# Two-layer hybrid attention decoder with dense and mixture-of-experts feed-forward blocks

A Trainium2 kernel in raw Bass, and a series of changes to it. Each change is traced through the code, then its result is given.

The kernel keeps 256 tokens of width 1024 in SBUF as two tiles of 128 partitions and runs two decoder layers, the first followed by a dense feed-forward block and the second by a mixture of experts. Each engine has its own instruction stream, and named semaphores with running counts order the streams; `link` additionally makes an engine wait for its own previous instruction. The Scalar engine makes the high parts of the operands and the Vector engine the low parts, and the Tensor engine multiplies them as three products into eight PSUM banks. Each of the four phases ends in `layer_norm`: the Vector engine computes the statistics, the Pool engine raises the variance to the power -0.5, the Scalar engine scales `ycat` in `normalise`, and the Vector engine applies the gain and bias rows into `x_sb`. The expert loop runs with `Fori` on the engines, and the result is stored tile by tile once `x_ln` reaches 7 and 8.

## The inputs

The reference program's inputs, by name, type and shape:

~~~text
x: float32 [1, 256, 1024]
c: float32 [1, 1024]
w_in: float32 [2, 1024, 2776]
w_a2: float32 [2, 16, 256]
b_a: float32 [2, 256]
gla_norm_g: float32 [2, 128]
w_out: float32 [2, 1024, 1024]
w_mod: float32 [2, 1024, 6144]
b_mod: float32 [2, 6144]
ln_g: float32 [2, 2, 1024]
ln_b: float32 [2, 2, 1024]
ffn_w_gate: float32 [1, 1024, 2816]
ffn_w_up: float32 [1, 1024, 2816]
ffn_w_down: float32 [1, 2816, 1024]
w_router: float32 [1, 1024, 8]
b_router: float32 [1, 8]
moe_w_gate: float32 [1, 8, 1024, 2816]
moe_w_up: float32 [1, 8, 1024, 2816]
moe_w_down: float32 [1, 8, 2816, 1024]
~~~

## The kernel

This version passes the check below. Parts that the changes do not touch are left out, as marked.

~~~python
from contextlib import ExitStack
import concourse.bass as bass
from concourse import mybir
F32 = mybir.dt.float32
F32R = mybir.dt.float32r
I32 = mybir.dt.int32
ALU = mybir.AluOpType
ACT = mybir.ActivationFunctionType
AX = mybir.AxisListType
P = 128
D = 1024
KT = D // P
T = 256
TT = T // P
DEPTH = 2
A_HEADS = 8
TOPK = min(256, T // 4)
B_HEADS = 4
B_DV = 128
RANK = 16
D_FF = 2816
FC = 256
STEPS = D_FF // FC
NE = 8
GATHER_AT = (7, 9)
UNITC = 256
ALPHA = (2 * DEPTH) ** 0.25
EPS = 1e-5
NEG = -1.0e30
FILL = -1.0e38
TAKEN = -3.0e38
SQ = 64 ** -0.5
BLK = 32
NBLK = P // BLK
AQ, AK, AV, IQ, IK, IW, BQ, BK, BV, BG, BA = 0, 512, 576, 640, 1152, 1216, 1224, 1480, 1736, 2248, 2760
U_IQ0, U_IQ1, U_IKW, U_AQ0, U_AQ1, U_AKV, U_BQ, U_BK, U_BA, U_BV0, U_BV1, U_BG0, U_BG1 = range(13)
W_IN_UNITS = [(IQ, 256), (IQ + 256, 256), (IK, 72), (AQ, 256), (AQ + 256, 256), (AK, 128), (BQ, 256),
              (BK, 256), (BA, RANK), (BV, 256), (BV + 256, 256), (BG, 256), (BG + 256, 256)]
NIN = len(W_IN_UNITS)
NU = NIN + D // UNITC
MOD_ROWS = [(l, a, k) for l in range(DEPTH) for a in range(0 if l else 2, 6) for k in range(KT)]
ROWS_L0 = 4 * KT
ROWS_AT_UNIT = {1: 3, 2: 3, 3: 3, 4: 3, 5: 4, 10: 3, 11: 3, 12: 3, 13: 3, 14: 4}
ROWS_STEP = 4
MOD_AT_STEP = {2 * a + 1: a for a in range(5)}
HEAD_GROUPS = [(0, range(0, 4), 128), (0, range(4, 8), 128)] + [(1, range(2 * g, 2 * g + 2), 256) for g in range(4)]
NG = len(HEAD_GROUPS)
def hybrid_decoder(nc, x, c, w_in, w_a2, b_a, gla_norm_g, w_out, w_mod, b_mod, ln_g, ln_b,
# ... lines 49 to 51 left out
    with ctx:
        top = [16640]
        def place(name, shape, dt=F32, at=None):
            size = 4
            for n in shape[1:]:
                size *= n
            size = (size + 31) // 32 * 32
            if at is None:
                at = top[0]
                top[0] += size
            return nc.alloc_sbuf_tensor_at(name, shape, dt, offset=at)
        def sem(name):
            return ctx.enter_context(nc.semaphore(name))
# ... lines 65 to 87 left out
        rev8 = place("rev8", [P, NE])
        half_neg = place("half_neg", [P, 8])
        stage = place("stage", [P, P])
        cols = place("cols", [P, P])
        modT = place("modT", [P, DEPTH * 48])
        c_act = place("c_act", [P, KT])
        stats = place("stats", [P, TT, 2, 6])
        mv = place("mv", [P, TT, 2])
        veps = place("veps", [P, TT])
        rstd = place("rstd", [P, TT])
        shift_n = place("shift_n", [P, TT])
        iw = place("iw", [P, TT, 8])
        top8 = place("top8", [P, 8])
        nmax = place("nmax", [P, TT, A_HEADS])
        rsum = place("rsum", [P, TT, A_HEADS])
        rinv = place("rinv", [P, TT, A_HEADS])
        ssq = place("ssq", [P, TT, B_HEADS])
        rms = place("rms", [P, TT, B_HEADS])
        gnorm = place("gnorm", [P, B_DV])
        nb127 = place("nb127", [P, 2])
        wr = place("wr", [P, KT, NE])
        br_row = place("br_row", [P, NE])
# ... lines 110 to 183 left out
        def half(tokens, i):
            return tokens[:, 4 * i:4 * i + 4, :].rearrange("p a b -> p (a b)").rearrange("p (k n) -> p k n", k=KT)
        xgH = [half(hT_H, i) for i in range(2)]
        xgL = [half(hT_L, i) for i in range(2)]
        gate3_row = mod_acc[1]
        bank = [ctx.enter_context(nc.psum_tensor(f"bank{i}", [P, 512], F32)) for i in range(8)]
        s = {}
        for name in """const x_ld stage_ld small_ld rows_ld wa2_ld pads stageT cols_rd cact mod_sum row_rd mod_ps modT x_ln xT_ps hfull hT_H hT_L
            gdiag g_ps g_row wH wL proj evac idx_ps relu idxacc dve_chain act_chain pool_chain z_ps az decay bcum
            qe ke kx_e kfac_rd gla_in at_ps at_sb at_msk o_ps ssq rms lg_ps lg_sb nmax pexp rinv pt_ps pt_sb pv_ps ycat
            yT_ps yT_H yT_L mv rstd x_n stored
            f_guH f_guL f_gu f_silu f_hid f_t f_tH f_tL f_dH f_dL f_d
            rt_ps lg8 expd sel rank_ps npass rdiag r_ps xmod xsplit xsplitL zeros G xg_ps xg_H xg_L
            m_guH m_guL m_gu m_silu m_hid m_t m_tH m_tL m_dH m_dL m_d m_st m_S m_sc m_acc m_yH m_yL m_end""".split():
            s[name] = sem("s_" + name)
        mod_ld = [sem(f"s_mod_ld{i}") for i in range(KT)]
        row_ld = [sem(f"s_row_ld{i}") for i in range(4)]
# ... lines 201 to 204 left out
        def unit_rows(u):
            n = sum(ROWS_AT_UNIT[v] for v in ROWS_AT_UNIT if v < u)
            return range(n, n + ROWS_AT_UNIT.get(u, 0))
        def step_rows(q):
            n = ROWS_L0 + ROWS_STEP * (q + 1)
            return range(n, n + ROWS_STEP)
        def mm3(out_ap, aH, aL, bH, bL, first, last):
            nc.tensor.matmul(out_ap, aH, bH, start=first, stop=False)
            nc.tensor.matmul(out_ap, aH, bL, start=False, stop=False)
            return nc.tensor.matmul(out_ap, aL, bH, start=False, stop=last)
# ... lines 215 to 222 left out
        def _(sp):
# ... lines 224 to 251 left out
            def dense_gu(q):
                if q == 0:
                    sp.wait_ge(s["wL"], NU)
                elif q == 1:
                    sp.wait_ge(s["yT_L"], 4)
                else:
                    sp.wait_ge(s["f_guL"], 2 * (q - 1))
# ... lines 259 to 273 left out
            sp.wait_ge(s["wL"], 2 * NU)
            sp.wait_ge(s["yT_L"], 8)
            def load_gate_up(e, st, slot, rows_split=None):
                f = slice(st * FC, (st + 1) * FC)
# ... lines 278 to 281 left out
            def load_down(e, st, slot):
                sp.dma_start(raw_d[slot][:], md[e, st * FC:(st + 1) * FC, :].rearrange("(k p) f -> p k f", p=P))\
                    .then_inc(m_ld["d"][slot], 16)
# ... lines 285 to 309 left out
            for t in range(TT):
                sp.wait_ge(s["x_ln"], 7 + t)
                sp.dma_start(out[0, t * P:(t + 1) * P, :], x_sb[:, t, :]).then_inc(s["stored"], 16)
            sp.wait_ge(s["stored"], 16 * TT)
        @block.gpsimd
        def _(pool):
            n = [0]
            def link(ins):
                n[0] += 1
                ins.then_inc(s["pool_chain"], 1)
                pool.wait_ge(s["pool_chain"], n[0])
# ... lines 321 to 341 left out
            pool.iota(rev8[:], pattern=[[-1, NE]], base=NE, channel_multiplier=0, allow_small_or_imprecise_dtypes=True)
            pool.memset(half_neg[:], -0.5).then_inc(s["const"], 1)
            def load_rows(ph):
                l, k = ph // 2, ph % 2
                pool.dma_start(lng_row[:], ln_g[l, k:k + 1, :].broadcast_to([P, D])).then_inc(s["rows_ld"], 16)
                pool.dma_start(lnb_row[:], ln_b[l, k:k + 1, :].broadcast_to([P, D])).then_inc(s["rows_ld"], 16)
            def norm_power(ph):
                for t in range(TT):
                    pool.wait_ge(s["mv"], ph * TT + t + 1)
                    link(pool.tensor_scalar(veps[:, t:t + 1], mv[:, t, 1:2], EPS, None, ALU.add))
                    link(pool.tensor_tensor(rstd[:, t:t + 1], veps[:, t:t + 1], half_neg[:, 0:1], ALU.pow))
                    pool.tensor_scalar(shift_n[:, t:t + 1], mv[:, t, 0:1], rstd[:, t:t + 1], -1.0, ALU.mult, ALU.mult)\
                        .then_inc(s["rstd"], 1)
            for l in range(DEPTH):
                if l:
                    pool.wait_ge(s["x_ln"], 4 * l)
                else:
                    pool.wait_ge(s["mod_sum"], 1)
# ... lines 360 to 366 left out
                for t in range(TT):
                    pool.wait_ge(s["ssq"], l * TT + t + 1)
                    link(pool.tensor_scalar(rms[:, t, :], ssq[:, t, :], 1.0 / B_DV, EPS, ALU.mult, ALU.add))
                    pool.tensor_tensor(rms[:, t, :], rms[:, t, :], half_neg[:, 4:8], ALU.pow).then_inc(s["rms"], 1)
                norm_power(2 * l)
                pool.wait_ge(s["x_ln"], 4 * l + 2)
                if l == 0:
                    load_rows(1)
# ... lines 375 to 381 left out
        def moe_act_down(act, q, it2):
            act.wait_ge(m_ld["d"][q % 2], it2 * (16 * STEPS) + 16 * ((q + 1) // 2 + 1))
            for j in range(2):
                act.wait_ge(s["m_d"], it2 * (4 * STEPS) + (2 * q + j + 3))
                nc.scalar.activation(d_H[:, j, :], raw_d[q % 2][:, j, :], ACT.Copy).then_inc(s["m_dH"], 1)
            act.wait_ge(s["m_t"], it2 * (2 * STEPS) + (q + 3))
            act.wait_ge(s["m_d"], it2 * (4 * STEPS) + (2 * q + 4))
            nc.scalar.activation(hidT_H[:, 0], bank[4][:, 0:256].rearrange("p (a t) -> p a t", a=2), ACT.Copy).then_inc(s["m_tH"], 1)
        @block.scalar
        def _(act):
            A = nc.scalar.activation
            n = [0]
            def link(ins):
                n[0] += 1
                ins.then_inc(s["act_chain"], 1)
                act.wait_ge(s["act_chain"], n[0])
            act.wait_ge(s["cols_rd"], 1)
            A(c_act[:], cols[:, 96:104], ACT.Silu).then_inc(s["cact"], 1)
            def conv_unit(l, u):
                act.wait_ge(w_ld[u % 2], 16 * (l * (9 if u % 2 == 0 else 8) + u // 2 + 1))
                if u >= 2:
                    act.wait_ge(s["proj"], l * NU + u - 1)
                elif l:
                    act.wait_ge(s["f_gu"], 2 * STEPS)
                dst, src = gu_H0[:, :, (u % 2) * 256:(u % 2) * 256 + 256], wraw[u % 2]
                if u in (U_IKW, U_AKV):
                    w = W_IN_UNITS[u][1] - 64
                    A(dst[:, :, 0:128].rearrange("p k (r c) -> p k r c", r=2),
                      src[:, :, 0:64].unsqueeze(2).broadcast_to([P, KT, 2, 64]), ACT.Copy)
                    A(dst[:, :, 128:128 + w], src[:, :, 64:64 + w], ACT.Copy).then_inc(s["wH"], 1)
                else:
                    w = unit_src(l, u)[1]
                    A(dst[:, :, 0:w], src[:, :, 0:w], ACT.Copy).then_inc(s["wH"], 1)
            def evacuate(l, u):
                b = bank[4 + u % 4]
                act.wait_ge(s["proj"], l * NU + u + 1)
                two = b[:].rearrange("p (a t) -> p a t", a=2)
                if u in (U_IQ0, U_IQ1):
                    last = A(iqT[:, 2 * u:2 * u + 2, :], two, ACT.Copy, scale=SQ)
                elif u in (U_AQ0, U_AQ1):
                    v = u - U_AQ0
                    last = A(aqT[:, 2 * v:2 * v + 2, :], two, ACT.Copy, scale=SQ)
                elif u in (U_IKW, U_AKV):
                    act.wait_ge(s["pads"], l + 1)
                    dst = ikP if u == U_IKW else akP
                    A(dst[0:64, 0, :], b[0:64, 0:T], ACT.Copy)
                    last = A(dst[64:128, 1, :], b[64:128, 0:T], ACT.Copy)
                    if u == U_IKW:
                        last = A(iw[:], b[:, T:T + 16].rearrange("p (t h) -> p t h", t=2), ACT.Copy, scale=8 ** -0.5)
                    else:
                        last = A(av[:], b[:, T:T + 128].rearrange("p (t h) -> p t h", t=2), ACT.Copy)
                elif u == U_BQ:
                    last = A(bqT[:], two, ACT.Copy, scale=SQ)
                elif u == U_BK:
                    last = A(bkT[:], two, ACT.Copy)
                elif u == U_BA:
                    last = A(baT[0:RANK, :], b[0:RANK, 0:T], ACT.Copy)
                elif u in (U_BV0, U_BV1):
                    v = u - U_BV0
                    last = A(bv[:, :, v * 256:v * 256 + 256], two, ACT.Copy)
                else:
                    v = u - U_BG0
                    last = A(sbg[:, :, v * 256:v * 256 + 256], two, ACT.Silu)
                last.then_inc(s["evac"], 1)
            def high_of_tokens(ph):
                for h in range(2):
                    act.wait_ge(s["hfull"], ph * KT + 4 * h + 4)
                    A(hT_H[:, 4 * h:4 * h + 4, :], hfull[:, 4 * h:4 * h + 4, :], ACT.Copy).then_inc(s["hT_H"], 1)
            def gate_row(ph, base=4, row=g_row):
                for h in range(2):
                    act.wait_ge(s["g_ps"], 2 * ph + h + 1)
                    A(row[:, h * 512:h * 512 + 512], bank[base + h][:], ACT.Copy).then_inc(s["g_row"], 1)
            def normalise(ph):
                for t in range(TT):
                    act.wait_ge(s["rstd"], TT * ph + t + 1)
                    A(ycat[:, t, :], ycat[:, t, :], ACT.Identity, scale=rstd[:, t:t + 1], bias=shift_n[:, t:t + 1])\
                        .then_inc(s["x_n"], 1)
            def mixer(l):
                conv_unit(l, 0)
                conv_unit(l, 1)
                if l:
                    normalise(2 * l - 1)
                high_of_tokens(2 * l)
                for u in range(NIN):
                    evacuate(l, u)
                    conv_unit(l, u + 2)
                    if u == U_IKW:
                        for k in range(NG):
                            act.wait_ge(s["idx_ps"], l * NG + k + 1)
                            if k >= 2:
                                act.wait_ge(s["idxacc"], l * NG + k - 1)
                            A(relu[k % 2][:], bank[k % 4][:], ACT.Relu).then_inc(s["relu"], 1)
                    if u == U_BV0:
                        act.wait_ge(s["z_ps"], l + 1)
                        for pr in range(2):
                            last = A(dec0[:, pr, :], bank[0][:, pr * T:(pr + 1) * T], ACT.Abs,
                                     bias=cols[:, 104 + 2 * l + pr:105 + 2 * l + pr])
                        link(last)
                        link(A(dec0[:], dec0[:], ACT.Exp, scale=-1.0))
                        A(dec0[:], dec0[:], ACT.Ln, bias=1.0).then_inc(s["az"], 1)
                    if u == U_BV1:
                        act.wait_ge(s["decay"], l + 1)
                        A(dec0[:], dec0[:], ACT.Exp).then_inc(s["qe"], 1)
                        for pr in range(2):
                            A(kx[:, pr, :], bT[:, pr, 0:P], ACT.Exp, scale=-1.0, bias=bT[:, pr, P - 1:P])
                            A(dec1[:, pr, 0:P], bT[:, pr, P:T], ACT.Exp, bias=nb127[:, pr:pr + 1]).then_inc(s["kx_e"], 1)
                        for pr in range(2):
                            act.wait_ge(s["kfac_rd"], 2 * l + pr + 1)
                            A(kfac[:, pr], kfac[:, pr], ACT.Exp).then_inc(s["ke"], 1)
                act.wait_ge(s["at_ps"], 3 * l + 3)
                A(at_sb[:, 2, :], bank[2][:], ACT.Copy).then_inc(s["at_sb"], 1)
                for t in range(TT):
                    act.wait_ge(s["o_ps"], l * TT + t + 1)
                    ob = bank[3] if t == 0 else bank[0]
                    for h in range(B_HEADS):
                        last = A(relu[t][:, h * B_DV:(h + 1) * B_DV], ob[:, h * B_DV:(h + 1) * B_DV], ACT.Square,
                                 accum_out=ssq[:, t, h:h + 1])
                    last.then_inc(s["ssq"], 1)
                for t in range(TT):
                    act.wait_ge(s["nmax"], l * TT + t + 1)
                    for h in range(A_HEADS):
                        last = A(prob[t][:, h, :], prob[t][:, h, :], ACT.Exp, bias=nmax[:, t, h:h + 1],
                                 accum_out=rsum[:, t, h:h + 1])
                    last.then_inc(s["pexp"], 1)
                    for g in range(2) if t == 0 else range(2, NG):
                        act.wait_ge(s["pt_ps"], l * NG + g + 1)
                        dst = pT0[:, 4 * g:4 * g + 4, :] if t == 0 else pT1[:, 4 * (g - 2):4 * (g - 2) + 4, :]
                        A(dst, bank[1 + g % 2][:].rearrange("p (a b) -> p a b", a=4), ACT.Copy).then_inc(s["pt_sb"], 1)
                for b in range(4):
                    act.wait_ge(s["yT_ps"], 4 * l + b + 1)
                    A(hT_H[:, 2 * b:2 * b + 2, :], bank[b][:].rearrange("p (a t) -> p a t", a=2), ACT.Copy)\
                        .then_inc(s["yT_H"], 1)
                for u in range(NIN + 2, NU):
                    conv_unit(l, u)
                    if u == NIN + 2:
                        gate_row(2 * l, 0)
            mixer(0)
            def dense_conv_gu(q):
                if q == 0:
                    act.wait_ge(s["proj"], NU)
                elif q == 1:
                    act.wait_ge(s["yT_L"], 4)
                else:
                    act.wait_ge(s["f_gu"], 2 * (q - 1))
                for i, (k, raw) in enumerate((("g", raw_g), ("u", raw_u))):
                    act.wait_ge(f_ld[k][q % 2], 16 * (q // 2 + 1))
                    A(gu_H[q % 2][:, :, i * FC:(i + 1) * FC], raw[q % 2][:], ACT.Copy).then_inc(s["f_guH"], 1)
            dense_conv_gu(0)
            normalise(0)
            gate_row(1)
            high_of_tokens(1)
            for q in range(STEPS + 1):
                if q + 1 < STEPS:
                    dense_conv_gu(q + 1)
                if q < STEPS:
# ... lines 537 to 540 left out
                if q >= 1:
                    act.wait_ge(f_ld["d"][(q - 1) % 2], 16 * ((q - 1) // 2 + 1))
                    for j in range(2):
                        if q >= 2:
                            act.wait_ge(s["f_d"], 4 * (q - 1))
                        A(d_H[:, j, :], raw_d[(q - 1) % 2][:, j, :], ACT.Copy).then_inc(s["f_dH"], 1)
                    act.wait_ge(s["f_t"], 2 * (q - 1) + 2)
                    if q >= 2:
                        act.wait_ge(s["f_d"], 4 * (q - 1))
                    A(hidT_H[:, 1], bank[7][:, 0:256].rearrange("p (a t) -> p a t", a=2), ACT.Copy).then_inc(s["f_tH"], 1)
                if q < STEPS:
# ... lines 552 to 556 left out
                    if q >= 1:
                        act.wait_ge(s["f_d"], 4 * (q - 1) + 2)
                    A(hidT_H[:, 0], bank[4][:, 0:256].rearrange("p (a t) -> p a t", a=2), ACT.Copy).then_inc(s["f_tH"], 1)
            mixer(1)
            def moe_conv_gu(q, it2):
                if q:
                    act.wait_ge(s["m_gu"], it2 * (2 * STEPS) + q)
                for i, (k, raw) in enumerate((("g", raw_g), ("u", raw_u))):
                    act.wait_ge(m_ld[k][q % 2], it2 * (16 * STEPS) + 16 * (q // 2 + 1))
                    A(gu_H[q % 2][:, :, i * FC:(i + 1) * FC], raw[q % 2][:], ACT.Copy).then_inc(s["m_guH"], 1)
            act.wait_ge(s["proj"], 2 * NU)
            moe_conv_gu(0, 0)
            normalise(2)
            gate_row(3, 1, gate3_row)
            for t in range(TT):
                act.wait_ge(s["xmod"], t + 1)
                A(xH[t][:], ycat[:, t, :], ACT.Copy).then_inc(s["xsplit"], 1)
            act.wait_ge(s["lg8"], 1)
            A(v2[:, 3, :], v2[:, 2, :], ACT.Exp).then_inc(s["expd"], 1)
            def high_gathered(E, b, dst):
                act.wait_ge(s["xg_ps"], E * 2 + (b + 1))
                A(dst[:, 4 * b:4 * b + 4, :], bank[5][:].rearrange("p (k n) -> p k n", k=4), ACT.Copy).then_inc(s["xg_H"], 1)
            def expert_rows(count):
                act.wait_ge(s["m_d"], count)
                for h in range(2):
                    A(yH[:, h * 512:h * 512 + 512], bank[2 + h][:], ACT.Copy).then_inc(s["m_yH"], 1)
# ... lines 583 to 586 left out
            with act.Fori(0, npass) as ps:
                with act.Fori(0, NE // 2) as pair:
                    it2 = ps * (NE // 2) + pair
                    for par in range(2):
                        E = it2 * 2 + par
# ... lines 592 to 599 left out
                            moe_act_down(act, q - 1, it2)
                            if st in GATHER_AT:
                                high_gathered(E + 1, GATHER_AT.index(st), xgH[1 - par])
            end2 = npass * (NE // 2)
            moe_act_down(act, -1, end2)
            expert_rows(end2 * (4 * STEPS) + 4)
            normalise(3)
        @block.tensor
        def _(pe):
            mm = nc.tensor.matmul
            def transposed_tokens(src, signal):
                for b in range(4):
                    for i in range(2):
                        for t in range(TT):
                            kt = 2 * b + i
                            last = nc.tensor.transpose(bank[b][:, i * T + t * P:i * T + (t + 1) * P],
                                                       src[:, t, kt * P:(kt + 1) * P], ident[:])
                    last.then_inc(s[signal], 1)
            def gate_row(ph, diag, base=4):
                pe.wait_ge(s["gdiag"], ph + 1)
                for h in range(2):
                    mm(bank[base + h][:], ones[:, 0:P], diag[:, h * 512:(h + 1) * 512], start=True, stop=True)\
                        .then_inc(s["g_ps"], 1)
# ... lines 623 to 628 left out
            def sum_chunk(acc, o):
                for k in range(KT):
                    last = mm(o[:, k:k + 1], acc[:, k * P:(k + 1) * P], ones[:, 0:1], start=True, stop=True)
                return last
            pe.wait_ge(s["mod_sum"], 1)
            sum_chunk(ycat[:, 0, :], bank[6][:, 0:KT])
            sum_chunk(ycat[:, 1, :], bank[6][:, KT:2 * KT]).then_inc(s["mod_ps"], 1)
            def project(l, u):
                pe.wait_ge(s["wL"], l * NU + u + 1)
# ... lines 638 to 645 left out
                elif u == NIN:
                    pe.wait_ge(s["yT_L"], 4 * (l + 1))
                elif u == NIN + 1 and l == 0:
                    pe.wait_ge(s["modT"], 5)
                b = bank[4 + (u % 4 if u < NIN else u - NIN)]
                base = (u % 2) * 256
                if l == 0 and u == U_BA:
                    for a in (2, 3):
                        pe.wait_ge(s["row_rd"], (a - 1) * KT)
                        sum_chunk(mod_acc[a % 2], b[:, T + a * KT:T + (a + 1) * KT]).then_inc(s["mod_ps"], 1)
                WH, WL = gu_H0[:, :, base:base + 256], gu_L0[:, :, base:base + 256]
                if u in (U_BV0, U_BV1, U_BG0, U_BG1) or u >= NIN:
# ... lines 658 to 684 left out
            def mixer(l):
                if l:
                    pe.wait_ge(s["x_ln"], 4 * l)
                    transposed_tokens(x_sb, "xT_ps")
                for u in range(NIN):
# ... lines 690 to 751 left out
                if l == 0:
                    pe.wait_ge(s["lg_sb"], NG)
                    for a in (4, 5):
                        pe.wait_ge(s["row_rd"], (a - 1) * KT)
                        sum_chunk(mod_acc[a % 2], bank[5][:, a * KT:(a + 1) * KT]).then_inc(s["mod_ps"], 1)
                pe.wait_ge(s["ycat"], l + 1)
                transposed_tokens(ycat, "yT_ps")
                for u in range(NIN, NU):
# ... lines 760 to 762 left out
            def gate_up(b, sH, sL, buf):
                for kt in range(KT):
                    last = mm3(b[:], sH(kt), sL(kt), gu_H[buf][:, kt, :], gu_L[buf][:, kt, :], kt == 0, kt == KT - 1)
                return last
            def hidden_transposes(t, b):
                for j in range(2):
                    last = nc.tensor.transpose(b[:, j * P:(j + 1) * P], hid[:, t, j * P:(j + 1) * P], ident[:])
                return last
# ... lines 771 to 776 left out
            mixer(0)
            pe.wait_ge(s["x_ln"], 2)
            transposed_tokens(x_sb, "xT_ps")
            gate_row(1, ycat[:, 0, :])
# ... lines 781 to 783 left out
            for q in range(STEPS + 1):
# ... lines 785 to 797 left out
                if q >= 1:
                    for t in range(2):
                        pe.wait_ge(s["f_tL"], 2 * p + 1 + t)
                        for j in range(2):
                            pe.wait_ge(s["f_dL"], 2 * p + j + 1)
                            down(t, j, ybank[t], p == 0 and j == 0, p == STEPS - 1 and j == 1).then_inc(s["f_d"], 1)
                if q < STEPS:
                    pe.wait_ge(s["f_hid"], 2 * q + 1)
                    if q in MOD_AT_STEP:
                        a = MOD_AT_STEP[q]
                        pe.wait_ge(s["row_rd"], ROWS_L0 + (a + 1) * KT)
                        pe.wait_ge(s["f_tL"], 2 * q)
                        sum_chunk(mod_acc[a % 2], bank[4][:, T:T + KT]).then_inc(s["mod_ps"], 1)
                    hidden_transposes(0, bank[4]).then_inc(s["f_t"], 1)
            pe.wait_ge(s["row_rd"], len(MOD_ROWS))
            sum_chunk(mod_acc[1], bank[4][:, T:T + KT]).then_inc(s["mod_ps"], 1)
            mixer(1)
            pe.wait_ge(s["x_ln"], 6)
            transposed_tokens(x_sb, "xT_ps")
            pe.wait_ge(s["rdiag"], 2)
            for i, b in enumerate((4, 5, 6, 3)):
                if i == 3:
                    pe.wait_ge(s["hfull"], 4 * KT)
                mm(bank[b][:], ones[:, 0:P], ycat[:, i // 2, (i % 2) * 512:(i % 2 + 1) * 512], start=True, stop=True)\
                    .then_inc(s["r_ps"], 1)
            pe.wait_ge(s["small_ld"], 32)
            for t in range(TT):
                for kt in range(KT):
                    last = mm(bank[7][:, t * NE:(t + 1) * NE], hfull[:, kt, t * P:(t + 1) * P], wr[:, kt, :],
                              start=(kt == 0), stop=(kt == KT - 1))
            last.then_inc(s["rt_ps"], 1)
            gate_row(3, mod_acc[0], 1)
            pe.wait_ge(s["sel"], 1)
            sel = rt[8]
            mm(bank[7][:, 16:24], upper[:], sel[:, 0, :], start=True, stop=True)
            mm(bank[7][:, 24:32], ones[:, 0:P], sel[:, 0, :], start=True, stop=False).then_inc(s["m_gu"], 1)
            mm(bank[7][:, 24:32], upper[:], sel[:, 1, :], start=False, stop=True).then_inc(s["m_t"], 1)
            mm(bank[7][:, 32:40], ones[:, 0:P], sel[:, 0, :], start=True, stop=False)
            mm(bank[7][:, 32:40], ones[:, 0:P], sel[:, 1, :], start=False, stop=True).then_inc(s["rank_ps"], 1)
            def gather(b):
                for i in range(4):
# ... lines 839 to 844 left out
            def scatter(i):
                t, h = i // 2, i % 2
                b = (5, 6, 7, 5)[i]
                tok, cc = slice(t * P, (t + 1) * P), slice(h * 512, (h + 1) * 512)
                mm(bank[b][:], one_S[:, tok], yH[:, cc], start=True, stop=False)
                mm(bank[b][:], one_S[:, tok], yL[:, cc], start=False, stop=True).then_inc(s["m_sc"], 1)
            pe.wait_ge(s["G"], 2)
            pe.wait_ge(s["xsplit"], 2)
            pe.wait_ge(s["xsplitL"], 2)
            gather(0)
            pe.wait_ge(s["xg_H"], 1)
            pe.wait_ge(s["xg_L"], 1)
            gather(1)
# ... lines 858 to 868 left out
            def moe_transposes(q, it2):
                pe.wait_ge(s["m_hid"], it2 * (2 * STEPS) + (q + 3))
                pe.wait_ge(s["m_tL"], it2 * (2 * STEPS) + (q + 2))
                hidden_transposes(0, bank[4]).then_inc(s["m_t"], 1)
            with pe.Fori(0, npass) as ps:
                with pe.Fori(0, NE // 2) as pair:
                    it2 = ps * (NE // 2) + pair
                    for par in range(2):
                        E = it2 * 2 + par
# ... lines 878 to 925 left out
        def _(dve):
            V = nc.vector
            n = [0]
            def link(ins):
                n[0] += 1
                ins.then_inc(s["dve_chain"], 1)
                dve.wait_ge(s["dve_chain"], n[0])
# ... lines 933 to 956 left out
            dve.wait_ge(s["modT"], 1)
            def gate_diag(ph, diag):
                g = modT[:, 48 * (ph // 2) + 16 + 24 * (ph % 2):48 * (ph // 2) + 24 + 24 * (ph % 2)]
                V.tensor_tensor(diag.rearrange("p (k t) -> p k t", k=KT), ident[:].unsqueeze(1).broadcast_to([P, KT, P]),
                                g.unsqueeze(2).broadcast_to([P, KT, P]), ALU.mult).then_inc(s["gdiag"], 1)
            def modulate(ph):
                base = 48 * (ph // 2) + 24 * (ph % 2)
                for kt in range(KT):
                    dve.wait_ge(s["xT_ps"], 4 * ph + kt // 2 + 1)
                    V.tensor_scalar(hfull[:, kt, :], bank[kt // 2][:, (kt % 2) * T:(kt % 2 + 1) * T],
                                    modT[:, base + 8 + kt:base + 9 + kt], modT[:, base + kt:base + kt + 1],
                                    ALU.mult, ALU.add).then_inc(s["hfull"], 1)
            def low_of_tokens(ph):
                for h in range(2):
                    k = slice(4 * h, 4 * h + 4)
                    dve.wait_ge(s["hT_H"], 2 * ph + h + 1)
                    V.tensor_tensor(hT_L[:, k, :], hfull[:, k, :], hT_H[:, k, :].bitcast(F32), ALU.subtract)\
                        .then_inc(s["hT_L"], 1)
# ... lines 975 to 989 left out
            def low_unit(l, u):
# ... lines 991 to 993 left out
                if u in (U_IKW, U_AKV):
# ... lines 995 to 997 left out
                    V.tensor_tensor(L[:, :, 128:128 + w], src[:, :, 64:64 + w], H[:, :, 128:128 + w].bitcast(F32),
                                    ALU.subtract).then_inc(s["wL"], 1)
                else:
                    w = unit_src(l, u)[1]
                    V.tensor_tensor(L[:, :, 0:w], src[:, :, 0:w], H[:, :, 0:w].bitcast(F32), ALU.subtract)\
                        .then_inc(s["wL"], 1)
            def layer_norm(ph, terms):
                dve.wait_ge(s["g_row"], 2 * ph + 2)
                dve.wait_ge(s["rows_ld"], 32 * (ph + 1))
                for t in range(TT):
                    terms(t)
                    link(V.scalar_tensor_tensor(out=ycat[:, t, :], in0=x_sb[:, t, :], scalar=ALPHA, in1=ycat[:, t, :],
                                                op0=ALU.mult, op1=ALU.add))
                    for h in range(2):
                        last = V.bn_stats(stats[:, t, h, :], ycat[:, t, h * 512:(h + 1) * 512])
                    link(last)
                    V.bn_aggr(mv[:, t, :], stats[:, t]).then_inc(s["mv"], 1)
                for t in range(TT):
                    dve.wait_ge(s["x_n"], TT * ph + t + 1)
                    link(V.tensor_tensor(ycat[:, t, :], ycat[:, t, :], lng_row[:], ALU.mult))
                    V.tensor_tensor(x_sb[:, t, :], ycat[:, t, :], lnb_row[:], ALU.add).then_inc(s["x_ln"], 1)
            def indexer(l):
                for k, (t, heads, keys) in enumerate(HEAD_GROUPS):
                    dve.wait_ge(s["relu"], l * NG + k + 1)
                    for i, h in enumerate(heads):
                        src = relu[k % 2][:, i * keys:(i + 1) * keys]
                        if h == 0:
                            last = V.tensor_scalar(score[t][:], src, iw[:, t, h:h + 1], None, ALU.mult)
                        else:
                            last = V.scalar_tensor_tensor(out=score[t][:], in0=src, scalar=iw[:, t, h:h + 1],
                                                          in1=score[t][:], op0=ALU.mult, op1=ALU.add)
                        if i < len(heads) - 1:
                            link(last)
                    last.then_inc(s["idxacc"], 1)
                    dve.wait_ge(s["idxacc"], l * NG + k + 1)
                for t in range(TT):
                    last = V.tensor_tensor(score[t][:], score[t][:], ahead[:, P:T] if t == 0 else ahead[:], ALU.add)
                link(last)
            def select(t):
# ... lines 1037 to 1040 left out
                link(V.tensor_tensor(dsel[t][:], score[t][:], dist[:, P:T] if t == 0 else dist[:], ALU.add))
            def decay(l):
                dve.wait_ge(s["z_ps"], l + 1)
                dve.wait_ge(s["az"], l + 1)
# ... lines 1045 to 1056 left out
                V.tensor_tensor(dec0[:].rearrange("p a (j b) -> p (a j) b", b=BLK), blocks,
                                mid.broadcast_to([P, 2 * T // BLK, BLK]), ALU.subtract).then_inc(s["decay"], 1)
                for pr in range(2):
                    b = bT[:, pr, :].rearrange("p (a n) -> p a n", a=2)
                    r = bT[:, pr, :].rearrange("p (a j b) -> p a j b", a=2, b=BLK)[:, :, :, BLK // 2:BLK // 2 + 1]
                    link(V.tensor_tensor(kfac[:, pr], r.broadcast_to([P, 2, NBLK, P]),
                                         b.unsqueeze(2).broadcast_to([P, 2, NBLK, P]), ALU.subtract))
                    V.tensor_scalar(kfac[:, pr], kfac[:, pr], 40.0, None, ALU.min).then_inc(s["kfac_rd"], 1)
            def decay_products(l):
                dve.wait_ge(s["evac"], l * NIN + U_BK + 1)
                dve.wait_ge(s["pads"], l + 1)
                dve.wait_ge(s["qe"], l + 1)
                dve.wait_ge(s["kx_e"], 2 * l + 2)
                for h in range(2):
                    p = slice(64 * h, 64 * h + 64)
# ... lines 1072 to 1074 left out
                for pr in range(2):
                    dve.wait_ge(s["ke"], 2 * l + pr + 1)
                    k = bkT[:, pr, :].rearrange("p (a n) -> p a n", a=2).unsqueeze(2).broadcast_to([P, 2, NBLK, P])
                    last = V.tensor_tensor(kfac[:, pr], kfac[:, pr], k, ALU.mult)
                last.then_inc(s["gla_in"], 1)
            def mixer(l):
# ... lines 1081 to 1107 left out
                for k, (t, heads, keys) in enumerate(HEAD_GROUPS):
# ... lines 1109 to 1114 left out
                    if k in (1, NG - 1):
                        dve.wait_ge(s["lg_sb"], l * NG + k + 1)
                        V.tensor_reduce(nmax[:, t, :], prob[t][:], AX.X, ALU.max, negate=True).then_inc(s["nmax"], 1)
                dve.wait_ge(s["evac"], l * NIN + NIN)
                dve.wait_ge(s["wa2_ld"], 32 * (l + 1))
# ... lines 1120 to 1130 left out
                for t in range(TT):
                    dve.wait_ge(s["pv_ps"], l * TT + t + 1)
                    link(V.reciprocal(rinv[:, t, :], rsum[:, t, :]))
                    last = V.tensor_tensor(ycat[:, t, 0:512].rearrange("p (h e) -> p h e", h=A_HEADS),
                                           bank[6 + t][:].rearrange("p (h e) -> p h e", h=A_HEADS),
                                           rinv[:, t, :].unsqueeze(2).broadcast_to([P, A_HEADS, 64]), ALU.mult)
                last.then_inc(s["ycat"], 1)
                if l == 0:
                    dve.wait_ge(s["mod_ps"], 5)
                    for a in (4, 5):
                        conditioning(0, a, bank[5][:, a * KT:(a + 1) * KT]).then_inc(s["modT"], 1)
                for b in range(4):
                    dve.wait_ge(s["yT_H"], 4 * l + b + 1)
                    k = slice(2 * b, 2 * b + 2)
                    V.tensor_tensor(hT_L[:, k, :], bank[b][:].rearrange("p (a t) -> p a t", a=2),
                                    hT_H[:, k, :].bitcast(F32), ALU.subtract).then_inc(s["yT_L"], 1)
                dve.wait_ge(s["modT"], 5 if l == 0 else 11)
                gate_diag(ph, prob0[:].rearrange("p h t -> p (h t)"))
# ... lines 1149 to 1170 left out
            for q in range(STEPS + 1):
# ... lines 1172 to 1179 left out
                if q >= 1:
# ... lines 1181 to 1185 left out
                    V.tensor_tensor(hidT_L[:, 1], bank[7][:, 0:256].rearrange("p (a t) -> p a t", a=2),
                                    hidT_H[:, 1].bitcast(F32), ALU.subtract).then_inc(s["f_tL"], 1)
                if q < STEPS:
                    dve.wait_ge(s["f_silu"], 2 * q + 2)
# ... lines 1190 to 1193 left out
                    dve.wait_ge(s["f_tH"], 2 * q + 1)
                    if q in MOD_AT_STEP:
                        conditioning(1, MOD_AT_STEP[q], bank[4][:, T:T + KT]).then_inc(s["modT"], 1)
                    V.tensor_tensor(hidT_L[:, 0], bank[4][:, 0:256].rearrange("p (a t) -> p a t", a=2),
                                    hidT_H[:, 0].bitcast(F32), ALU.subtract).then_inc(s["f_tL"], 1)
            def dense_terms(t):
                dve.wait_ge(s["f_d"], 4 * STEPS - (2 if t == 0 else 0))
                for h in range(2):
                    cc = slice(h * 512, (h + 1) * 512)
                    last = V.tensor_tensor(ycat[:, t, cc], bank[(2, 5)[t] + h][:], g_row[:, cc], ALU.mult)
                link(last)
            layer_norm(1, dense_terms)
            dve.wait_ge(s["mod_ps"], 11)
            conditioning(1, 5, bank[4][:, T:T + KT]).then_inc(s["modT"], 1)
            mixer(1)
            V.memset(tick[:, 0:1], 0.0).then_inc(s["m_guL"], 4)
            V.memset(tick[:, 1:2], 0.0).then_inc(s["m_dL"], 4)
            V.memset(tick[:, 2:3], 0.0).then_inc(s["m_hid"], 2)
            V.memset(tick[:, 3:4], 0.0).then_inc(s["m_tL"], 1)
            V.memset(tick[:, 5:6], 0.0).then_inc(s["m_S"], 1)
            def diagonal(c0, out_ap):
                return V.tensor_tensor(out_ap.rearrange("p (k t) -> p k t", k=KT), ident[:].unsqueeze(1).broadcast_to([P, KT, P]),
                                       modT[:, c0:c0 + KT].unsqueeze(2).broadcast_to([P, KT, P]), ALU.mult)
            dve.wait_ge(s["x_ln"], 6)
            for t, a in enumerate((4, 3)):
                diagonal(48 + 8 * a, ycat[:, t, :]).then_inc(s["rdiag"], 1)
            gate_diag(3, mod_acc[0][:])
            modulate(3)
            dve.wait_ge(s["rt_ps"], 1)
            dve.wait_ge(s["small_ld"], 32)
            lg, cand, oh1, lg2, oh2, tmp, gate = rt[0], rt[1], rt[2], rt[3], rt[4], rt[5], rt[6]
            rank, sel, rank_m = rt[7], rt[8], rt[9]
            def wide(v):
                return v.unsqueeze(2).broadcast_to([P, TT, NE])
# ... lines 1228 to 1239 left out
            V.tensor_tensor(sel[:], oh1[:], oh2[:], ALU.add).then_inc(s["sel"], 1)
            V.tensor_tensor(v2[:, 2, :], v2[:, 1, :], v2[:, 0, :], ALU.subtract).then_inc(s["lg8"], 1)
            dve.wait_ge(s["r_ps"], 4)
            for t in range(TT):
                for i, b in enumerate((4, 5)):
# ... lines 1245 to 1261 left out
            def one_hot(col):
                for t in range(TT):
                    V.tensor_scalar(one_G[:, t, :], slot_id[:], rank_tab[:, t, col], None, ALU.is_equal).then_inc(s["G"], 1)
            one_hot(slice(0, 1))
            for t in range(TT):
                dve.wait_ge(s["xsplit"], t + 1)
                last = V.tensor_tensor(xL[t][:], ycat[:, t, :], xH[t][:].bitcast(F32), ALU.subtract)
                last.then_inc(s["xsplitL"], 1)
            dve.wait_ge(s["expd"], 1)
            link(V.tensor_scalar(v2[:, 4, :], v2[:, 3, :], 1.0, None, ALU.add))
            link(V.reciprocal(v2[:, 0, :], v2[:, 4, :]))
# ... lines 1273 to 1278 left out
            dve.wait_ge(s["xsplitL"], 2)
            V.memset(ycat[:], 0.0).then_inc(s["m_acc"], 4)
            def moe_low_gu(q, it2):
                for i, raw in enumerate((raw_g, raw_u)):
# ... lines 1283 to 1286 left out
            def low_gathered(E, b, dst):
                dve.wait_ge(s["xg_ps"], E * 2 + (b + 1))
                V.tensor_copy(dst[:, 4 * b:4 * b + 4, :], bank[6][:].rearrange("p (k n) -> p k n", k=4)).then_inc(s["xg_L"], 1)
            def moe_low_down(q, it2):
# ... lines 1291 to 1295 left out
                V.tensor_tensor(hidT_L[:, 0], bank[4][:, 0:256].rearrange("p (a t) -> p a t", a=2),
                                hidT_H[:, 0].bitcast(F32), ALU.subtract).then_inc(s["m_tL"], 1)
            def expert_rows(E):
                for h in range(2):
                    dve.wait_ge(s["m_yH"], E * 2 + (h + 1))
                    cc = slice(h * 512, (h + 1) * 512)
                    V.tensor_tensor(yL[:, cc], bank[2 + h][:], yH[:, cc].bitcast(F32), ALU.subtract).then_inc(s["m_yL"], 1)
            def accumulate(E, quarters):
                for i in quarters:
# ... lines 1305 to 1316 left out
            with dve.Fori(0, npass) as ps:
                with dve.Fori(0, NE // 2) as pair:
                    it2 = ps * (NE // 2) + pair
                    for par in range(2):
                        E = it2 * 2 + par
# ... lines 1322 to 1348 left out
            def moe_terms(t):
                link(V.tensor_tensor(ycat[:, t, :], ycat[:, t, :], gate3_row[:], ALU.mult))
            layer_norm(3, moe_terms)
_INS = ["x", "c", "w_in", "w_a2", "b_a", "gla_norm_g", "w_out", "w_mod", "b_mod", "ln_g", "ln_b",
        "ffn_w_gate", "ffn_w_up", "ffn_w_down", "w_router", "b_router", "moe_w_gate", "moe_w_up", "moe_w_down"]
_OUTS = [((1, T, D), "float32")]
def kernel(**inputs):
# ... lines 1356 to 1360 left out
    for name in _INS:
        a = np.ascontiguousarray(inputs[name])
        arrays[f"in_{name}_dram"] = a
        args.append(nc.dram_tensor(f"in_{name}_dram", a.shape, mybir.dt.from_np(a.dtype), kind="ExternalInput").ap())
    for i, (shape, dtype) in enumerate(_OUTS):
        args.append(nc.dram_tensor(f"out_{i}_dram", shape, mybir.dt.from_np(np.dtype(dtype)), kind="ExternalOutput").ap())
# ... lines 1367 to 1370 left out
~~~

## The check

Each version is built for the chip and then run in the instruction-level simulator with its race detector on. The run must end, and the outputs must be finite and agree with the reference within bounds. A version can fail by a data race (a PSUM bank conflict among them), a semaphore race, a deadlock, NaN or inf, wrong values, a read of memory that it has not written, or a refusal by the build. The simulator fills memory that was never written with NaN and refuses most reads of bytes that still belong to an earlier tile.

## Change 1, to the kernel above

~~~diff
--- before.py
+++ after.py
@@ -95,7 +95,6 @@
         mv = place("mv", [P, TT, 2])
         veps = place("veps", [P, TT])
         rstd = place("rstd", [P, TT])
-        shift_n = place("shift_n", [P, TT])
         iw = place("iw", [P, TT, 8])
         top8 = place("top8", [P, 8])
         nmax = place("nmax", [P, TT, A_HEADS])
@@ -191,7 +190,7 @@
         for name in """const x_ld stage_ld small_ld rows_ld wa2_ld pads stageT cols_rd cact mod_sum row_rd mod_ps modT x_ln xT_ps hfull hT_H hT_L
             gdiag g_ps g_row wH wL proj evac idx_ps relu idxacc dve_chain act_chain pool_chain z_ps az decay bcum
             qe ke kx_e kfac_rd gla_in at_ps at_sb at_msk o_ps ssq rms lg_ps lg_sb nmax pexp rinv pt_ps pt_sb pv_ps ycat
-            yT_ps yT_H yT_L mv rstd x_n stored
+            yT_ps yT_H yT_L mv rstd stored
             f_guH f_guL f_gu f_silu f_hid f_t f_tH f_tL f_dH f_dL f_d
             rt_ps lg8 expd sel rank_ps npass rdiag r_ps xmod xsplit xsplitL zeros G xg_ps xg_H xg_L
             m_guH m_guL m_gu m_silu m_hid m_t m_tH m_tL m_dH m_dL m_d m_st m_S m_sc m_acc m_yH m_yL m_end""".split():
@@ -349,8 +348,7 @@
                 for t in range(TT):
                     pool.wait_ge(s["mv"], ph * TT + t + 1)
                     link(pool.tensor_scalar(veps[:, t:t + 1], mv[:, t, 1:2], EPS, None, ALU.add))
-                    link(pool.tensor_tensor(rstd[:, t:t + 1], veps[:, t:t + 1], half_neg[:, 0:1], ALU.pow))
-                    pool.tensor_scalar(shift_n[:, t:t + 1], mv[:, t, 0:1], rstd[:, t:t + 1], -1.0, ALU.mult, ALU.mult)\
+                    pool.tensor_tensor(rstd[:, t:t + 1], veps[:, t:t + 1], half_neg[:, 0:1], ALU.pow)\
                         .then_inc(s["rstd"], 1)
             for l in range(DEPTH):
                 if l:
@@ -451,16 +449,9 @@
                 for h in range(2):
                     act.wait_ge(s["g_ps"], 2 * ph + h + 1)
                     A(row[:, h * 512:h * 512 + 512], bank[base + h][:], ACT.Copy).then_inc(s["g_row"], 1)
-            def normalise(ph):
-                for t in range(TT):
-                    act.wait_ge(s["rstd"], TT * ph + t + 1)
-                    A(ycat[:, t, :], ycat[:, t, :], ACT.Identity, scale=rstd[:, t:t + 1], bias=shift_n[:, t:t + 1])\
-                        .then_inc(s["x_n"], 1)
             def mixer(l):
                 conv_unit(l, 0)
                 conv_unit(l, 1)
-                if l:
-                    normalise(2 * l - 1)
                 high_of_tokens(2 * l)
                 for u in range(NIN):
                     evacuate(l, u)
@@ -527,7 +518,6 @@
                     act.wait_ge(f_ld[k][q % 2], 16 * (q // 2 + 1))
                     A(gu_H[q % 2][:, :, i * FC:(i + 1) * FC], raw[q % 2][:], ACT.Copy).then_inc(s["f_guH"], 1)
             dense_conv_gu(0)
-            normalise(0)
             gate_row(1)
             high_of_tokens(1)
             for q in range(STEPS + 1):
@@ -564,9 +554,9 @@
                 for i, (k, raw) in enumerate((("g", raw_g), ("u", raw_u))):
                     act.wait_ge(m_ld[k][q % 2], it2 * (16 * STEPS) + 16 * (q // 2 + 1))
                     A(gu_H[q % 2][:, :, i * FC:(i + 1) * FC], raw[q % 2][:], ACT.Copy).then_inc(s["m_guH"], 1)
+            act.wait_ge(s["x_ln"], 6)
             act.wait_ge(s["proj"], 2 * NU)
             moe_conv_gu(0, 0)
-            normalise(2)
             gate_row(3, 1, gate3_row)
             for t in range(TT):
                 act.wait_ge(s["xmod"], t + 1)
@@ -603,7 +593,6 @@
             end2 = npass * (NE // 2)
             moe_act_down(act, -1, end2)
             expert_rows(end2 * (4 * STEPS) + 4)
-            normalise(3)
         @block.tensor
         def _(pe):
             mm = nc.tensor.matmul
@@ -1013,7 +1002,10 @@
                     link(last)
                     V.bn_aggr(mv[:, t, :], stats[:, t]).then_inc(s["mv"], 1)
                 for t in range(TT):
-                    dve.wait_ge(s["x_n"], TT * ph + t + 1)
+                    dve.wait_ge(s["rstd"], TT * ph + t + 1)
+                    dve.wait_ge(s["mv"], TT * ph + t + 1)
+                    link(V.tensor_scalar(ycat[:, t, :], ycat[:, t, :], mv[:, t, 0:1], rstd[:, t:t + 1],
+                                         ALU.subtract, ALU.mult))
                     link(V.tensor_tensor(ycat[:, t, :], ycat[:, t, :], lng_row[:], ALU.mult))
                     V.tensor_tensor(x_sb[:, t, :], ycat[:, t, :], lnb_row[:], ALU.add).then_inc(s["x_ln"], 1)
             def indexer(l):
~~~

The layer norm's scaling of `ycat` moves from `normalise` on the Scalar engine to a `tensor_scalar` in `layer_norm` on the Vector engine, and `shift_n` and `x_n` go. Two things are to be checked: whether `mv` and `rstd` of tile `t` are complete when that `tensor_scalar` reads them, and whether the remaining waits, `x_ln` included, give the Scalar engine every ordering that `normalise` gave it.

`V.bn_aggr(mv[:, t, :], stats[:, t])` raises `mv` once per tile, to `TT * ph + t + 1`. The Pool engine waits for that count, links `veps`, and its `pow` writes `rstd[:, t:t + 1]` and raises `rstd` on completion. The new `tensor_scalar` stands behind both semaphores at `TT * ph + t + 1`, so both columns are complete, and `link` holds the `lng_row` multiply until the scaled row is written.

`normalise(0)` stood before `gate_row(1)`, which overwrites `g_row`. That writer waits for `g_ps` 3 and 4, raised only after `pe.wait_ge(s["x_ln"], 2)`, when phase 0 has read `g_row`. `high_of_tokens(2)` waits for `hfull` 20, which follows `xT_ps` 9 and 10, behind `pe.wait_ge(s["x_ln"], 4 * l)`.

After phase 2 the added wait asks for `x_ln` 6, three phases of `TT` = 2. That phase needs `g_row` 6, raised inside `mixer(1)` ahead of the wait, so no circle forms. `normalise(3)` was the stream's last call, and the stores wait for `x_ln` 7 and 8 themselves.

Verdict: it passes the check.

Result: the version passed the check.

## Change 2, on top of change 1

~~~diff
--- before.py
+++ after.py
@@ -1206,7 +1206,6 @@
             def diagonal(c0, out_ap):
                 return V.tensor_tensor(out_ap.rearrange("p (k t) -> p k t", k=KT), ident[:].unsqueeze(1).broadcast_to([P, KT, P]),
                                        modT[:, c0:c0 + KT].unsqueeze(2).broadcast_to([P, KT, P]), ALU.mult)
-            dve.wait_ge(s["x_ln"], 6)
             for t, a in enumerate((4, 3)):
                 diagonal(48 + 8 * a, ycat[:, t, :]).then_inc(s["rdiag"], 1)
             gate_diag(3, mod_acc[0][:])
~~~

The Vector engine's wait for `x_ln` to reach 6, ahead of the two `diagonal` calls, is removed. Two things are to be checked: whether the last reads of `ycat` in `layer_norm(2, ...)` are ordered before the `diagonal` writes to the same tiles, and whether `modT` and `mod_acc[0]` are ready for `diagonal` and `gate_diag(3, ...)` by waits that remain.

In `layer_norm(2, ...)` each tile ends with `V.tensor_tensor(x_sb[:, t, :], ycat[:, t, :], lnb_row[:], ALU.add)`, which raises `x_ln` but is not passed to `link`. For tile 1 the last linked instruction is the `lng_row` multiply, one instruction before that read. The engine then issues five `tick` memsets, waits for none of them, and reaches `diagonal(48 + 8 * a, ycat[:, t, :])`. The second call, `t` = 1 and `a` = 3, overwrites `ycat[:, 1, :]` with no wait that covers the read: a data race. The Trainium skill, under "VectorE: DVE Perf Modes", finds one intervening instruction enough to remove a stale read after a write; it reports no measurement of a write after a read such as this one, and for this pair the check requires a wait or an explicit drain, whatever else stands between.

`modT` columns 72 to 95 are read here, and `mixer(1)` has already waited for `modT` 11. The last `sum_chunk` over `mod_acc[0]` gives the tenth `mod_ps`, and `dve.wait_ge(s["mod_ps"], 11)` precedes `mixer(1)`. Both are ready; the tile 1 write alone breaks.

Verdict: it fails with a data race.

Result: the version failed with a data race.

~~~text
RaceCondition: Single-core race (core 0)
WRITE(ycat_53) without proper synchronization with prior op READ(ycat_53) which is DVE instruction #556, but this WRITE is only synchronized with DVE instructions through #555.
Prior Instruction I-8548 : DVE TensorTensor wait:S[s_dve_chain]>=149 out=[dt.float32@x_sb_49_set+1024:[[2048, 128], [1, 1024]]] in=[dt.float32@ycat_53_set+1024:[[2048, 128], [1, 1024]], dt.float32@lnb_row_56_set:[[1024, 128], [1, 1024]]] op=AluOpType.add  update:S[s_x_ln]++1
Current Instruction I-8555 : DVE TensorTensor out=[dt.float32@ycat_53_set+1024:[[2048, 128], [1, 1024]]] in=[dt.float32@ident_61_set:[[128, 128], [0, 8], [1, 128]], dt.float32@modT_72_set+72:[[96, 128], [1, 8], [0, 128]]] op=AluOpType.mult  update:S[s_rdiag]++1
~~~

## Change 3, to the kernel above

~~~diff
--- before.py
+++ after.py
@@ -1214,11 +1214,9 @@
             def diagonal(c0, out_ap):
                 return V.tensor_tensor(out_ap.rearrange("p (k t) -> p k t", k=KT), ident[:].unsqueeze(1).broadcast_to([P, KT, P]),
                                        modT[:, c0:c0 + KT].unsqueeze(2).broadcast_to([P, KT, P]), ALU.mult)
-            dve.wait_ge(s["x_ln"], 6)
             for t, a in enumerate((4, 3)):
                 diagonal(48 + 8 * a, ycat[:, t, :]).then_inc(s["rdiag"], 1)
             gate_diag(3, mod_acc[0][:])
-            modulate(3)
             dve.wait_ge(s["rt_ps"], 1)
             dve.wait_ge(s["small_ld"], 32)
             lg, cand, oh1, lg2, oh2, tmp, gate = rt[0], rt[1], rt[2], rt[3], rt[4], rt[5], rt[6]
~~~

The Vector engine's wait for `x_ln` to reach 6 and its call `modulate(3)` are removed ahead of the router. Two things are to be checked: whether the `diagonal` writes to `ycat` come after the last reads of it in `layer_norm(2, ...)`, and whether `hfull` holds the tokens and its semaphore the count `4 * KT` that the Tensor engine's router section requires.

The last instruction of `layer_norm(2, ...)` for tile 1 is `V.tensor_tensor(x_sb[:, t, :], ycat[:, t, :], lnb_row[:], ALU.add)`. It raises `x_ln` to 6 and is not linked; the last link before it covers the `lng_row` multiply. With the wait for 6 gone, the engine issues five `tick` memsets without waiting for them and then the `diagonal` calls. The one with `t` = 1 and `a` = 3 overwrites `ycat[:, 1, :]`, and no wait stands between it and that read. This is a data race.

`modulate` raises `hfull` `KT` = 8 times per phase, so phases 0 to 2 bring it to 24. The Tensor engine waits for `4 * KT` = 32 before its fourth `r_ps` matmul, stops there, and never reaches `last.then_inc(s["rt_ps"], 1)`. The Vector engine stops at `dve.wait_ge(s["rt_ps"], 1)`, with the `modulate(3)` that would supply the missing eight gone. This second fault is a deadlock. The `diagonal` writes are issued before that `rt_ps` wait, so the race is met first.

Verdict: it fails with a data race.

Result: the version failed with a data race.

~~~text
RaceCondition: Single-core race (core 0)
WRITE(ycat_53) without proper synchronization with prior op READ(ycat_53) which is DVE instruction #550, but this WRITE is only synchronized with DVE instructions through #549.
Prior Instruction I-8562 : DVE TensorTensor wait:S[s_dve_chain]>=143 out=[dt.float32@x_sb_49_set+1024:[[2048, 128], [1, 1024]]] in=[dt.float32@ycat_53_set+1024:[[2048, 128], [1, 1024]], dt.float32@lnb_row_56_set:[[1024, 128], [1, 1024]]] op=AluOpType.add  update:S[s_x_ln]++1
Current Instruction I-8569 : DVE TensorTensor out=[dt.float32@ycat_53_set+1024:[[2048, 128], [1, 1024]]] in=[dt.float32@ident_61_set:[[128, 128], [0, 8], [1, 128]], dt.float32@modT_72_set+72:[[96, 128], [1, 8], [0, 128]]] op=AluOpType.mult  update:S[s_rdiag]++1
~~~
